# A change to a kernel

A Trainium2 kernel in raw Bass. Each change is traced through the code before it is run; then its result is given, and at the end why.

## The inputs

From the reference program:

~~~python
D_MODEL = 1024
BATCH = 1
SEQ = 256
DEPTH = 1
DEC_BATCH = 1
DEC_SEQ = 1024
PAST_LEN = 128
A_HEADS = 8
A_HEAD_DIM = 64
A_WIDTH = A_HEADS * A_HEAD_DIM
A_CONV = 5
A_CHUNK = 64
B_GROUPS = ((128, 1), (512, 4), (2048, 16))
B_HEADS_PER_GROUP = 4
B_HEADS = B_HEADS_PER_GROUP * len(B_GROUPS)
B_HEAD_DIM = 64
B_WIDTH = B_HEADS * B_HEAD_DIM
B_OUT_WIDTH = B_HEADS_PER_GROUP * B_HEAD_DIM
B_BLOCK = 64
N_EXPERTS = 16
D_EXPERT = 1024
CAPACITY_FACTOR = 2
EPS = 1e-6
NEG = -1e30
SPLIT_POINTS = (3 * A_WIDTH,
                4 * A_WIDTH,
                4 * A_WIDTH + 2 * A_HEADS,
                4 * A_WIDTH + 4 * A_HEADS,
                4 * A_WIDTH + 4 * A_HEADS + 3 * B_WIDTH)
IN_WIDTH = 4 * A_WIDTH + 4 * A_HEADS + 3 * B_WIDTH + 2 * D_MODEL
kernel_name = "hybrid_deltanet_dilated_attn_ec_moe_encoder"
_drawn_inputs = setup_inputs
def setup_inputs(seed: int = 0) -> dict:
    key = jax.random.key(seed)
    ks = jax.random.split(key, 20)
    f32 = jnp.float32
    nrm = lambda k, shape, scale: jax.random.normal(k, shape, f32) * scale
    dt0 = jnp.exp(jax.random.uniform(ks[6], (DEPTH, 2, A_HEADS), f32, math.log(1e-3), math.log(1e-1)))
    return {
        "x_prompt": nrm(ks[0], (BATCH, SEQ, D_MODEL), 1.0),
        "x_sample": nrm(ks[1], (DEC_BATCH, DEC_SEQ, D_MODEL), 1.0),
        "norm_mix": 1.0 + nrm(ks[2], (DEPTH, D_MODEL), 0.02),
        "w_in": nrm(ks[3], (DEPTH, D_MODEL, IN_WIDTH), D_MODEL ** -0.5),
        "conv_w": nrm(ks[4], (DEPTH, A_CONV, 3 * A_WIDTH), A_CONV ** -0.5),
        "a_log": jnp.log(jax.random.uniform(ks[5], (DEPTH, 2, A_HEADS), f32, 1.0, 16.0)),
        "dt_bias": dt0 + jnp.log(-jnp.expm1(-dt0)),
        "a_norm": 1.0 + nrm(ks[7], (DEPTH, A_HEAD_DIM), 0.02),
        "w_proj_a": nrm(ks[8], (DEPTH, A_WIDTH, D_MODEL), A_WIDTH ** -0.5),
        "w_proj_b": nrm(ks[9], (DEPTH, B_OUT_WIDTH, D_MODEL), B_OUT_WIDTH ** -0.5),
        "w_out": nrm(ks[10], (DEPTH, D_MODEL, D_MODEL), D_MODEL ** -0.5),
        "norm_ffn": 1.0 + nrm(ks[11], (DEPTH, D_MODEL), 0.02),
        "w_router": nrm(ks[12], (DEPTH, D_MODEL, N_EXPERTS), D_MODEL ** -0.5),
        "w_gate": nrm(ks[13], (DEPTH, N_EXPERTS, D_MODEL, D_EXPERT), D_MODEL ** -0.5),
        "w_up": nrm(ks[14], (DEPTH, N_EXPERTS, D_MODEL, D_EXPERT), D_MODEL ** -0.5),
        "w_down": nrm(ks[15], (DEPTH, N_EXPERTS, D_EXPERT, D_MODEL), D_EXPERT ** -0.5),
        "norm_final": 1.0 + nrm(ks[16], (D_MODEL,), 0.02),
    }
def setup_inputs(seed=0):
    import zlib
    import numpy as np
    out = dict(_drawn_inputs(seed))
    spreads = {}
    factors = {'norm_mix': 2.969, 'a_norm': 4.656, 'norm_ffn': 3.375, 'norm_final': 2.861}
    for name, (base, spread) in spreads.items():
        noise = np.random.default_rng([zlib.crc32(name.encode()), seed]).standard_normal(out[name].shape)
        drawn = base * np.exp(spread * noise) if base else spread * noise
        out[name] = __import__('jax').numpy.asarray(drawn.astype(out[name].dtype))
    for name, factor in factors.items():
        out[name] = (out[name] * factor).astype(out[name].dtype)
    return out
~~~

## The kernel

This version passes the check below. Parts that the changes do not touch are left out, as marked.

~~~python
from contextlib import ExitStack, contextmanager
from dataclasses import dataclass
import numpy as np
import concourse.bass as bass
from concourse import mybir
ALU = mybir.AluOpType
ACT = mybir.ActivationFunctionType
F32 = mybir.dt.float32
U32 = mybir.dt.uint32
AX = mybir.AxisListType
P = 128
D = 1024
KT = D // P
TS, TP = 1024, 256
T = TS + TP
NT = T // P
# ... lines 17 to 20 left out
A_TILES = 12
NORMED = 8
TURNED_FROM = 4
TOK_COLS = 3360
# ... lines 25 to 27 left out
def signals(nc):
    held = []
    def signal(name):
        held.append(nc.alloc_semaphore(name))
# ... lines 32 to 35 left out
HEADS, HD = 8, 64
CH = 64
STEPS = T // CH
# ... lines 39 to 67 left out
def channel_weights(nc, ctx):
    sb = lambda n, d: ctx.enter_context(nc.sbuf_tensor(n, [P, 2, KT, P], d))
    sem = nc.alloc_semaphore
    return ChannelWeights(sb("ch_w", F32), sb("ch_w_rounded", F32R), sb("ch_w_rest", F32R), [sem(f"ch_w_ready{b}") for b in range(2)], sem("ch_w_rounded"), sem("ch_w_split"),
                          ctx.enter_context(nc.psum_tensor("ch_wide", [P, 2, 2, 512], F32)), sem("ch_proj_done"))
# ... lines 73 to 76 left out
def phase_norm(nc, io, nT, nT_lo, ident, weights, spare):
    with ExitStack() as ctx:
        sb = lambda n, s, d=F32: ctx.enter_context(nc.sbuf_tensor(n, s, d))
        ps = lambda n, s: ctx.enter_context(nc.psum_tensor(n, s, F32))
        sem = ctx.enter_context(signals(nc))
# ... lines 82 to 96 left out
        const_in = sem("p1_const_in")
# ... lines 98 to 105 left out
        with nc.Block() as block:
            @block.sync
            def _(sp):
# ... lines 109 to 119 left out
            def _(pool):
                pool.memset(root_in[:], 1.0).then_inc(root_ready, 1)
            @block.scalar
            def _(act):
# ... lines 124 to 156 left out
            def _(dve):
# ... lines 158 to 189 left out
            def _(pe):
# ... lines 191 to 216 left out
PAD = 64
QK_COLS = PAD + TS + PAD + TP + PAD
GROUPS = (1, 4, 16)
def phase_channels(nc, io, dr, nT, nT_lo, ident, weights, tokens):
    with ExitStack() as ctx:
        sb = lambda n, s, d=F32: ctx.enter_context(nc.sbuf_tensor(n, s, d))
        ps = lambda n, s: ctx.enter_context(nc.psum_tensor(n, s, F32))
        sem = ctx.enter_context(signals(nc))
# ... lines 225 to 270 left out
        with nc.Block() as block:
            @block.sync
            def _(sp):
                def load(c, b):
                    if not early(c, 2):
                        sp.wait_ge(w_split, c - 1)
                    sp.dma_start(wbuf[:, b], io["w_ch"][bass.ds(c, 1)].rearrange("a p k c -> (a p) k c")).then_inc(w_ready[b], 16)
# ... lines 278 to 300 left out
            def _(pool):
# ... lines 302 to 327 left out
            def _(pe):
# ... lines 329 to 382 left out
            def _(act):
# ... lines 384 to 398 left out
                def inverse_norm(c):
# ... lines 400 to 403 left out
                    act.activation(rn[:, 0:TS], aux[:, 0:2, :], ACT.Ln, bias=eps[:]).then_inc(ln_done, 1)
                    act.activation(rn[:, TS + 2:], aux[:, 2, 0:TP], ACT.Ln, bias=eps[:]).then_inc(ln_done, 1)
                    act.wait_ge(ln_done, 2 * c + 2)
                    act.activation(rn[:], rn[:], ACT.Exp, scale=power[:, bass.ds(c, 1)]).then_inc(rn_done, 1)
# ... lines 408 to 457 left out
            def _(dve):
# ... lines 459 to 496 left out
                dve.wait_ge(tokens.loaded, 16)
                dve.tensor_copy(tokens.rounded[:], tokens.whole[:]).then_inc(tokens.rounded_done, 1)
                dve.wait_ge(tokens.rounded_done, 1)
                rest(dve, tokens.rest[:], tokens.whole[:], tokens.rounded[:]).then_inc(tokens.split_done, 1)
GH = 4
WIN = 2 * P
OUT_W = GH * HD + 2 * GH
V_ROWS = QK_COLS
UNIT_HEADS = [2 * (s % 2) + s // 2 for s in range(GH)]
LOADED_AHEAD = 3
# ... lines 507 to 513 stand in the diff
def v_blocks(n):
    low = n if ORDER[n] >= TS // P else n + 1
    return low, low + 1
def bias_of(t, g):
# ... lines 518 to 533 stand in the diff
        s = sb("at_s", [P, 2, GH, WIN])
# ... lines 535 to 547 stand in the diff
        scored = sem("at_scored")
        biased = sem("at_biased")
        low_done = sem("at_low_done")
        exp_done = sem("at_exp_done")
# ... lines 552 to 556 left out
        def places_of(t):
            tile = ORDER[t]
            prompt = tile >= TS // P
            first, n = (TS, TP) if prompt else (0, TS)
# ... lines 561 to 567 left out
                    out.append((rows[phase, at:at + P, :], (slice(0, P), g)))
                else:
                    for x in range(P // length):
                        out.append((rows[tile * (P // length) + x], (slice(x * length, (x + 1) * length), g)))
# ... lines 572 to 578 stand in the diff
                if bias_of(tile, g) not in FIRST_TABLES + OTHER_TABLES:
                    OTHER_TABLES.append(bias_of(tile, g))
# ... lines 581 to 600 stand in the diff
                        sp.wait_ge(weighed, 3 * (t - LOADED_AHEAD + 1))
                    for h, m in enumerate(v_blocks(t)):
                        if t == 0 or m > v_blocks(t - 1)[1]:
                            sp.dma_start(v[:, m % V_RING], vrows[q0 - PAD + h * P:q0 - PAD + h * P + P]).then_inc(v_loaded[m % V_RING], 16)
                def load_tables(t):
                    for n in OTHER_TABLES:
                        if n in [bias_of(ORDER[t], g) for g in range(3)] and not any(n == bias_of(ORDER[x], g) for x in range(t) for g in range(3)):
                            sp.dma_start(distance[:, n], io["att_distance"][n]).then_inc(distance_loaded[n], 16)
                def store(t):
                    for rows, part in places_of(t):
# ... lines 611 to 617 stand in the diff
                        load_tables(t + 1)
                    if t >= LOADED_AHEAD:
                        store(t - LOADED_AHEAD)
                    if t == LOADED_AHEAD:
# ... lines 622 to 629 stand in the diff
                for t in range(NT, NT + LOADED_AHEAD):
                    sp.wait_ge(stored[t % LOADED_AHEAD], stores_before(t))
            @block.gpsimd
            def _(pool):
# ... lines 634 to 644 stand in the diff
                for n in OTHER_TABLES:
                    pool.wait_ge(bias_pool[n], GH)
                inverse.begin(pool, 0)
                inverse.rows(pool, 0, 0, BLK - 1)
# ... lines 649 to 651 left out
            def _(pe):
                def score(u):
                    t, g = u // 3, u % 3
                    pair, at = t // 2, t % 2 * P
                    b = pair % PAIRS_AHEAD
                    pe.wait_ge(qk_loaded[b][g], 32 * (pair // PAIRS_AHEAD + 1))
# ... lines 658 to 663 left out
                def turn(u):
# ... lines 665 to 668 left out
                    for half in range(2):
                        for slot in range(GH):
                            mm = pe.transpose(turned[:, half, slot, :], p[:, u % 3, slot, half * P:(half + 1) * P], ident[:])
                    mm.then_inc(turned_done, 1)
                def weigh(u):
# ... lines 674 to 683 left out
                    for slot, h in enumerate(UNIT_HEADS):
                        for half in range(2):
                            for queries in (slice(0, PAD), slice(PAD, P)):
# ... lines 687 to 698 stand in the diff
                        turn(u - 2)
                keep_busy(pe, scores[:, 0, 0, 0, 0:P], ident, 24)
            @block.scalar
            def _(act):
                def rows_out(u):
                    t, g = u // 3, u % 3
                    act.wait_ge(weighed, u + 1)
                    act.copy(stage[:, t % LOADED_AHEAD, g, 0:GH * HD], values[:, u % 2, 0:GH * HD]).then_inc(row_done, 1)
# ... lines 707 to 711 left out
                def exponentials(u):
# ... lines 713 to 717 left out
                    for slot, h in enumerate(UNIT_HEADS):
                        e = act.activation(p[:, u % 3, slot, :], s[:, u % 2, slot, :], ACT.Exp, scale=-1.0, bias=stage[:, b, g, GH * HD + h:GH * HD + h + 1],
                                           accum_out=stage[:, b, g, GH * HD + GH + h:GH * HD + GH + h + 1])
                    e.then_inc(exp_done, 1)
# ... lines 722 to 728 stand in the diff
                    if 0 <= u - 2 < UNITS:
                        turned_out(u - 2)
                    if u < UNITS:
                        exponentials(u)
            @block.vector
            def _(dve):
                def minima(u):
                    t, g = u // 3, u % 3
                    b = t % LOADED_AHEAD
                    n = bias_of(ORDER[t], g)
                    if n in FIRST_TABLES:
                        dve.wait_ge(bias_act[n], 2)
                        dve.wait_ge(bias_pool[n], GH - 2)
                    else:
                        dve.wait_ge(bias_pool[n], GH)
# ... lines 744 to 746 left out
                    dve.scalar_tensor_tensor(out=s[:, u % 2].rearrange("p h c -> p (h c)"), in0=scores[:, u % 2].rearrange("p a j c -> p (a j c)"), scalar=-HD ** -0.5,
                                             in1=bias[:, n].rearrange("p h c -> p (h c)"), op0=ALU.mult, op1=ALU.add).then_inc(biased, 1)
# ... lines 749 to 763 left out
BIASES = 8
PICKED = ((0, 0), (1, 0), (TS // P - 1, 0), (0, 1), (1, 1), (0, 2), (TS // P, 1), (TS // P, 2))
SLOPES = [float(x) for x in (2.0 ** (-8.0 * np.arange(1, 13) / 12)).astype(np.float32)]
def slope_of(n, slot):
    return SLOPES[PICKED[n][1] * GH + UNIT_HEADS[slot]]
# ... lines 769 to 781 left out
BLK = 32
FAR = (slice(0, BLK), slice(P - BLK, P))
NEAR = (slice(BLK, 2 * BLK), slice(2 * BLK, 3 * BLK))
NH = HEADS
def places(s, prompt):
# ... lines 787 to 790 left out
def scored_at(s):
    return SCORED.index(s)
# ... lines 793 to 800 left out
class TokenWeights:
    def __init__(self, nc, ctx):
        sb = lambda n, s, d=F32: ctx.enter_context(nc.sbuf_tensor(n, s, d))
        self.whole = sb("tk_w", [P, KT, TOK_BLOCK])
        self.rounded = sb("tk_w_rounded_first", [P, KT, TOK_BLOCK], F32R)
        self.rest = sb("tk_w_rest_first", [P, KT, TOK_BLOCK], F32R)
        self.stage = sb("tk_stage_second", [P, NT, TOK_BLOCK])
        self.loaded = nc.alloc_semaphore("tk_w_ready")
# ... lines 809 to 815 stand in the diff
        sem = ctx.enter_context(signals(nc))
        BANKS = 4
        PARTS = 4
        wbuf, w_ready = tokens.whole, tokens.loaded
        w_hi = (tokens.rounded, sb("tk_w_rounded", [P, KT, TOK_BLOCK], F32R))
        w_lo = (tokens.rest, sb("tk_w_rest", [P, KT, TOK_BLOCK], F32R))
        stage = (sb("tk_stage", [P, NT, TOK_BLOCK]), tokens.stage)
        bias = sb("dc_bias", [P, 2, HEADS])
# ... lines 824 to 836 left out
        rows = sb("sc_rows", [P, 2, 2 * NH, CH])
        cols = sb("sc_cols", [P, 2, 5, NH])
# ... lines 839 to 845 left out
        prod = ps("sc_prod", [P, 2, NH, P])
# ... lines 847 to 861 left out
        const_in = sem("sc_const_in")
        qk_loaded = [sem(f"sc_qk_loaded{b}") for b in range(2)]
        rows_loaded = [sem(f"sc_rows_loaded{b}") for b in range(2)]
        laq_stored = [sem(f"sc_laq_stored{b}") for b in range(2)]
        diag_stored = [sem(f"sc_diag_stored{b}") for b in range(2)]
# ... lines 867 to 885 left out
        def due(n, lag):
            return [j for j in range(STEPS) if step_at(j) + lag == n]
        LAQ_STORES = 2
        SLOTS_N = range(GROUP_COUNT + 4)
        part_of = lambda part: slice(part * KT // PARTS, (part + 1) * KT // PARTS)
        with nc.Block() as block:
            @block.sync
            def _(sp):
                def load_weights(c):
                    if c >= 2:
                        sp.wait_ge(w_split, PARTS * (c - 1))
                    sp.dma_start(wbuf[:], io["w_tok"][c]).then_inc(w_ready, 16)
# ... lines 898 to 903 stand in the diff
                            sp.dma_start(dr["proj_tok"][rows, c * TOK_BLOCK:].rearrange("(t p) c -> p t c", p=P), stage[c % 2][:, 2 * pair:2 * pair + 2]).then_inc(last_stored, 16)
                        return
                    for parity in range(2):
# ... lines 907 to 914 left out
                def load_step(j):
                    b, pair = j % 2, j // 2
# ... lines 917 to 927 left out
                    if b == 0:
                        if pair >= 2:
                            sp.wait_ge(prod_done, pair - 1)
                        for d, chunk in enumerate(chunks_of(j)):
                            sp.dma_start(qk[halves[d], pair % 2], dr["qkv_ch"][chunk, :, 0:2 * NH, :]).then_inc(qk_loaded[pair % 2], 16)
                def store_step(j):
                    b = j % 2
                    sp.wait_ge(lt_done, j + 1)
                    for d in range(2):
                        sp.dma_start(dr["diag"][d, j].rearrange("h k r c -> (k r) h c"), diag[side(j, d), b]).then_inc(diag_stored[b], 16)
                        sp.dma_start(dr["off"][j, d], off[far(j, d), b].rearrange("p h c -> p (h c)")).then_inc(diag_stored[b], 16)
                def load_blocks_of(m):
                    for b in range(2):
                        sp.wait_ge(diag_stored[b], 64 * (BATCH // 2) * (m + 1))
# ... lines 942 to 945 left out
                sp.dma_start(bias[:].rearrange("p d h -> p (d h)"), io["dt_bias"].partition_broadcast(P)).then_inc(dc_loaded, 16)
                sp.dma_start(rate[:].rearrange("p d h -> p (d h)"), io["a_log"].partition_broadcast(P)).then_inc(dc_loaded, 16)
                sp.dma_start(tri, io["tri"]).then_inc(dc_loaded, 16)
                sp.dma_start(causal[0][:], io["causal"]).then_inc(const_in, 16)
                for d, half in enumerate(halves):
                    sp.dma_start(causal[1][halves[1 - d]], io["causal"][half, :]).then_inc(const_in, 16)
                for n in SLOTS_N:
# ... lines 953 to 963 left out
                    for s in due(n, 3):
                        if s % BATCH_STRIDE == BATCH_STRIDE - 1 and s != STEPS - 1:
                            load_blocks_of(s // BATCH_STRIDE)
                store_block(TOK_BLOCKS - 1)
# ... lines 968 to 976 stand in the diff
                pool.wait_ge(zeroed, 1)
                for r in (0, PAD + TS, 2 * PAD + TS + TP):
                    pool.dma_start(dr["v_att"][:, r:r + PAD, :].rearrange("g p c -> p g c"), zero).then_inc(pads_built, 16)
                def build_values():
                    pool.wait_ge(stored[0], 32)
                    pool.wait_ge(stored[1], 16)
                    for g_, f in enumerate(GROUPS):
                        for base, at, length in ((PAD, 0, TS), (2 * PAD + TS, TS, TP)):
# ... lines 985 to 987 left out
                def scaled_keys(s):
# ... lines 989 to 991 left out
                    if s >= 2:
                        pool.wait_ge(laq_stored[b], LAQ_STORES * 16 * (s // 2))
                    pool.tensor_tensor(laq[:, b, 3], laq[:, b, 2], rows[:, b, 0:NH, :], ALU.mult).then_inc(kt_scaled, 1)
                    pool.wait_ge(kt_scaled, s + 1)
                    pair = s // 2
                    pool.wait_ge(qk_loaded[pair % 2], 32 * (pair // 2 + 1))
                    pool.tensor_tensor(laq[:, b, 3], laq[:, b, 3], qk[:, pair % 2, NH:, :], ALU.mult).then_inc(kt_done, 1)
# ... lines 999 to 1013 left out
            def _(pe):
# ... lines 1015 to 1038 left out
                def products(pair):
                    b = pair % 2
                    pe.wait_ge(qk_loaded[b], 32 * (pair // 2 + 1))
                    if pair >= 2:
                        pe.wait_ge(lt_done, 2 * pair - 2)
# ... lines 1044 to 1064 left out
            def _(act):
                def copy_out(n):
                    c, t = n // NT, n % NT
                    act.wait_ge(mm_done, n + 1)
                    if t == 0 and c == 1:
                        act.wait_ge(tokens.rows_stored, 32)
# ... lines 1071 to 1075 left out
                def growth(s):
                    b = s % 2
                    act.wait_ge(rows_loaded[b], 64 * (s // 2 + 1))
                    if s >= 2:
                        act.wait_ge(laq_stored[b], LAQ_STORES * 16 * (s // 2))
# ... lines 1081 to 1086 left out
                def store_products(j):
# ... lines 1088 to 1091 left out
                    for d, half in enumerate(halves):
                        act.dma_start(dr["laq"][j][half, :], laq[side(j, d), b, 1:4].rearrange("p k h c -> p (k h c)")).then_inc(laq_stored[b], 16)
                for n in SLOTS_N:
# ... lines 1095 to 1098 left out
                    if n == 10:
# ... lines 1100 to 1102 left out
                        act.activation(tmp, ba[:, :, 0:2, :], ACT.Exp, scale=-1.0).then_inc(a_step, 1)
                        act.activation(rate[:], rate[:], ACT.Exp).then_inc(a_step, 1)
                    if n == 12:
# ... lines 1106 to 1108 left out
                        act.activation(tmp, tmp, ACT.Exp, scale=-1.0).then_inc(a_step, 1)
                        act.wait_ge(a_step, 4)
                        act.activation(tmp, tmp, ACT.Ln, bias=1.0).then_inc(a_step, 1)
# ... lines 1112 to 1121 left out
            def _(dve):
# ... lines 1123 to 1181 left out
                def combine(s):
                    b, pair = s % 2, s // 2
# ... lines 1184 to 1191 left out
                    dve.wait_ge(qk_loaded[pair % 2], 32 * (pair // 2 + 1))
                    dve.scalar_tensor_tensor(out=laq[:, b, 2], in0=qk[:, pair % 2, 0:NH, :], scalar=HD ** -0.5, in1=laq[:, b, 2],
                                             op0=ALU.mult, op1=ALU.mult).then_inc(qt_done, 1)
                    dve.wait_ge(prod_done, pair + 1)
# ... lines 1196 to 1198 left out
                def negated(s):
                    b = s % 2
                    if s >= 2:
                        dve.wait_ge(diag_stored[b], 64 * (s // 2))
# ... lines 1203 to 1213 left out
                for n in SLOTS_N:
# ... lines 1215 to 1225 left out
                    if n == 17:
                        decay_rows()
                        dve.wait_ge(const_in, 48)
# ... lines 1229 to 1243 left out
class BlockInverse:
    def __init__(self, dr, sem, room, name, groups):
        square = lambda a: a.rearrange("p (g r c) -> p g r c", g=groups, c=BLK)
        size = groups * BLOCK
        self.dr, self.groups = dr, groups
        self.u, self.x = square(room[:, 0:size]), square(room[:, size:2 * size])
        self.flat = room[:, size:2 * size]
        self.term = room[:, 2 * size:2 * size + groups * TERMS]
        names = ("loaded", "lowered", "cleared", "ones", "terms", "rows", "turned", "out")
        self.loaded, self.lowered, self.cleared, self.ones, self.terms, self.rows_done, self.turned, self.out = (sem(f"{name}_inverse_{n}") for n in names)
# ... lines 1254 to 1258 left out
    def load(self, engine, first):
        for g in range(self.groups):
            s = first + BATCH * g
            for d, dst in enumerate((self.x, self.u)):
                half = slice(CH * d, CH * d + CH)
                engine.dma_start(dst[half, g], self.dr["diag"][d, s:s + BATCH].rearrange("s h k r c -> (s h k) r c")).then_inc(self.loaded, 16)
# ... lines 1265 to 1272 left out
    def rows(self, engine, n, lo, hi):
        for m in range(lo, hi):
            below, known = slice(m + 1, BLK), slice(0, m + 1)
            shape = [P, self.groups, BLK - 1 - m, m + 1]
# ... lines 1277 to 1280 left out
            engine.tensor_tensor(t, self.u[:, :, below, m:m + 1].to_broadcast(shape), self.x[:, :, m:m + 1, known].to_broadcast(shape), ALU.mult).then_inc(self.terms, 1)
# ... lines 1282 to 1320 left out
def load_columns(engine, dr, cols, loaded):
    by_chunk = dr["cols"].rearrange("(n t) c -> t n c", t=CH)
    engine.dma_start(cols[0:HD].rearrange("p n k h -> p n (k h)"), by_chunk[:, :, 0:COLS]).then_inc(loaded, 16)
    for first, last in ((0, S_STEPS), (S_STEPS, STEPS)):
        engine.dma_start(cols[HD:P, first:last].rearrange("p n k h -> p n (k h)"), by_chunk[:, first:last][:, ::-1, COLS:]).then_inc(loaded, 16)
@dataclass
class EarlyLoads:
# ... lines 1328 to 1333 left out
    cols: object
    spread: object
    const_in: object
# ... lines 1337 to 1348 stand in the diff
        load_attended(engine, dr, self.at[s], self.loaded[s], s)
def early_loads(nc, ctx):
    sb = lambda n, shape: ctx.enter_context(nc.sbuf_tensor(n, shape, F32))
    of = {n: [sb(f"dl_{n}{r}", shape) for r in range(LOADED_EARLY)] for n, shape in DELTA_SHAPES.items()}
    spread = sb("dl_spread", [P, CH])
    cols = sb("dl_cols", [P, STEPS, 5, NH])
    return EarlyLoads(**of, cols=cols, spread=spread, const_in=nc.alloc_semaphore("dl_const_in"),
                      blocks=[nc.alloc_semaphore(f"dl_blocks_in{b}") for b in range(LOADED_EARLY)], loaded=[nc.alloc_semaphore(f"dl_loaded{b}") for b in range(LOADED_EARLY)])
MIXER_STEPS = (4, 7, 10, 13)
FIRST_TILE_STEP = STEPS - 3
def phase_delta(nc, io, dr, ident, begun, load_mixer, first_tile):
    with ExitStack() as ctx:
        sb = lambda n, s, d=F32: ctx.enter_context(nc.sbuf_tensor(n, s, d))
        ps = lambda n, s: ctx.enter_context(nc.psum_tensor(n, s, F32))
        sem = ctx.enter_context(signals(nc))
        ring = lambda name, early: [*early, *(sb(f"dl_{name}{r}", DELTA_SHAPES[name]) for r in range(LOADED_EARLY, RING))]
        at, qk, off, x0, x1, kv = (ring(n, e) for n, e in zip(DELTA_SHAPES, (begun.at, begun.qk, begun.off, begun.x0, begun.x1, begun.kv)))
        cols = begun.cols
# ... lines 1367 to 1370 left out
        prod = sb("dl_prod", [P, NH, BLK])
# ... lines 1372 to 1376 left out
        spread = begun.spread
# ... lines 1378 to 1382 left out
        const_in = begun.const_in
        blocks = [*begun.blocks, *(sem(f"dl_blocks_in{b}") for b in range(LOADED_EARLY, RING))]
        loaded = [*begun.loaded, *(sem(f"dl_loaded{b}") for b in range(LOADED_EARLY, RING))]
# ... lines 1386 to 1389 left out
        prod_out, xt_out, r_out, kept_out, v_out, o_out = (sem(f"dl_{n}_out") for n in ("prod", "xt", "r", "kept", "v", "o"))
# ... lines 1391 to 1393 left out
        with nc.Block() as block:
            @block.sync
            def _(sp):
                def tokens(s, d):
# ... lines 1398 to 1426 left out
                for b in range(RING):
                    sp.wait_ge(stored[b], stores_of(b, STEPS))
            @block.gpsimd
            def _(pool):
                pool.memset(state[:], 0.0).then_inc(state_ready, 1)
                pool.wait_ge(const_in, EarlyLoads.CONSTANTS)
                def prepare(s, b, i):
# ... lines 1434 to 1437 left out
                    pool.tensor_tensor(xt[:, b].rearrange("p h (k c) -> p h k c", c=BLK), x1[b][:].unsqueeze(2).to_broadcast([P, NH, CH // BLK, BLK]),
                                       spread[:].rearrange("p (k c) -> p k c", c=BLK).unsqueeze(1).to_broadcast([P, NH, CH // BLK, BLK]), ALU.mult).then_inc(xt_ready, 1)
# ... lines 1440 to 1449 left out
            def _(pe):
# ... lines 1451 to 1529 left out
            def _(act):
# ... lines 1531 to 1550 left out
            def _(dve):
# ... lines 1552 to 1594 left out
    return dict(causal=f(causal), spread=f(r // BLK == c // BLK))
# ... lines 1596 to 1600 left out
def next_place(nc):
    return -(-nc.sbuf_base // 32) * 32
def shared_weights(nc, ctx, io):
    held_at = next_place(nc)
    held = ctx.enter_context(nc.sbuf_tensor("weights", [P, HELD, KT, PIECE], F32))
# ... lines 1606 to 1610 left out
    rows = lambda w: w.rearrange("(k p) c -> p k c", p=P)
    def load_mixer_first(engine, n):
# ... lines 1613 to 1626 left out
class FirstTile:
    def __init__(self, nc, ctx, held):
        sb = lambda n, s: ctx.enter_context(nc.sbuf_tensor(n, s, F32))
        room = held[:, 6:8].rearrange("p s k c -> p (s k c)")
        width = HEADS * HD
        self.gates = held[:, 3].rearrange("p k c -> p (k c)")
        self.od = room[:, 0:2 * width].rearrange("p (d c) -> p d c", d=2)
        self.z = room[:, 2 * width:3 * width]
        self.sq = room[:, 3 * width:4 * width]
        self.att = room[:, 4 * width:4 * width + 3 * OUT_W].rearrange("p (g c) -> p g c", g=3)
        self.wv = room[:, 6 * width:6 * width + 3 * GH * HD].rearrange("p (g c) -> p g c", g=3)
        self.on = sb("ft_on", [P, width])
        self.ob = sb("ft_ob", [P, GH * HD])
        self.st = sb("ft_st", [P, 128])
        self.again = sb("ft_again", [P, HD])
        self.eps = sb("ft_eps", [P, 1])
        names = ("loaded", "eps", "sum", "sq", "mean", "dm", "silu", "ln", "rstd", "exp", "gated", "on", "weighted")
        self.loaded, self.eps_set, self.summed, self.squared, self.mean, self.dm, self.silu, self.ln, self.rstd, self.exp, self.gate_done, self.on_done, self.weighted_done = (
            nc.alloc_semaphore(f"ft_{n}") for n in names)
    LOADS = 6
    def load(self, sp, io, dr):
        rows = slice(0, P)
        for d in range(2):
            sp.dma_start(self.od[:, d], dr["o_delta"][d, rows, :]).then_inc(self.loaded, 16)
        sp.dma_start(self.z, dr["proj_tok"][rows, Z_AT:Z_AT + HEADS * HD]).then_inc(self.loaded, 16)
        sp.dma_start(self.att.rearrange("p g c -> p (g c)"), dr["att_out"][rows, :]).then_inc(self.loaded, 16)
        sp.dma_start(self.gates, dr["proj_tok"][rows, GATE_AT:GATE_AT + 2 * D]).then_inc(self.loaded, 16)
        sp.dma_start(self.again[:], io["a_norm"].partition_broadcast(P)).then_inc(self.loaded, 16)
# ... lines 1655 to 1660 left out
    def scale(self, pool):
# ... lines 1662 to 1719 left out
class Routing:
    def __init__(self, nc, ctx):
        sb = lambda n, s, d=F32: ctx.enter_context(nc.sbuf_tensor(n, s, d))
        self.sample_idx = sb("rt_sample_idx", [CAP_S, EXPERTS], U32)
        self.gang_idx = sb("rt_gang_idx", [GANG * CAP_P, GANGS], U32)
        self.quarter_idx = sb("rt_quarter_idx", [QUARTERS * CAP_P, EXPERTS], U32)
        self.gain_s = sb("rt_gain_s", [CAP_S, EXPERTS])
        self.gain_p = sb("rt_gain_p", [QUARTERS * CAP_P, EXPERTS])
def phase_merge(nc, io, dr, ident, weights, weights_ready, rest_ready, load_rest, load_ahead, first_tile, routing, held_at):
    with ExitStack() as ctx:
        sb = lambda n, s, d=F32: ctx.enter_context(nc.sbuf_tensor(n, s, d))
        ps = lambda n, s: ctx.enter_context(nc.psum_tensor(n, s, F32))
        sem = ctx.enter_context(signals(nc))
# ... lines 1733 to 1798 left out
        with nc.Block() as block:
            @block.sync
            def _(sp):
                def load(t):
                    b, r = t % 2, slice(t * P, t * P + P)
                    if t >= 2:
                        sp.wait_ge(S["on_done"], t - 1)
                        sp.wait_ge(S["ob_done"], t - 1)
                    for d in range(2):
                        sp.dma_start(od[:, b, d], dr["o_delta"][d, r, :]).then_inc(inputs[b], 16)
                    sp.dma_start(z[:, b], dr["proj_tok"][r, Z_AT:Z_AT + NH_D]).then_inc(inputs[b], 16)
                    sp.dma_start(att[:, b].rearrange("p g c -> p (g c)"), dr["att_out"][r, :]).then_inc(inputs[b], 16)
                    if t >= 3:
                        sp.wait_ge(S["mixed"], 2 * (t - 2))
                    sp.dma_start(gates[:, t % 3], dr["proj_tok"][r, GATE_AT:GATE_AT + 2 * D]).then_inc(gates_in[t % 3], 16)
# ... lines 1814 to 1845 left out
            def _(pool):
# ... lines 1847 to 1899 left out
            def _(pe):
# ... lines 1901 to 2073 left out
            def _(act):
# ... lines 2075 to 2165 left out
            def _(dve):
# ... lines 2167 to 2237 left out
                def normed(t):
# ... lines 2239 to 2394 left out
PIECE = 2 * P
# ... lines 2396 to 2399 left out
HELD = 8
# ... lines 2401 to 2406 left out
def phase_experts(nc, io, dr, ident, held, w_loaded, routing, y):
    with ExitStack() as ctx:
        sb = lambda n, s, d=F32: ctx.enter_context(nc.sbuf_tensor(n, s, d))
        ps = lambda n, s: ctx.enter_context(nc.psum_tensor(n, s, F32))
        sem = ctx.enter_context(signals(nc))
# ... lines 2412 to 2442 left out
        at = lambda e, n: NP * e + n
# ... lines 2444 to 2465 left out
        with nc.Block() as block:
            @block.sync
            def _(sp):
# ... lines 2469 to 2488 left out
            def _(pool):
# ... lines 2490 to 2523 left out
            def _(pe):
# ... lines 2525 to 2623 left out
            def _(act):
# ... lines 2625 to 2653 left out
                def rows_out(e):
# ... lines 2655 to 2659 left out
                    act.activation(yp[:], yp_acc[:, 0], ACT.Copy, scale=gain_p[:, e:e + 1]).then_inc(y_out, 1)
# ... lines 2661 to 2709 left out
            def _(dve):
# ... lines 2711 to 2796 left out
def layer(nc, io, y):
    dram = lambda n, s, d=F32: nc.dram_tensor(n, s, d, kind="Internal").ap()
    dr = dict(
        qkv_ch=dram("qkv_ch", [STEPS, HD, A_TILES * P // HD, CH]), qkv_tok=dram("qkv_tok", [T, A_TILES * P]),
        qk_att=dram("qk_att", [A_TILES * P, QK_COLS]), proj_tok=dram("proj_tok", [T, TOK_COLS]),
        cols=dram("cols", [T, 2 * COLS]), rows=dram("rows", [2, STEPS, 2 * HEADS, CH]),
        v_att=dram("v_att", [3, V_ROWS, GH * HD]), att_out=dram("att_out", [T, 3 * OUT_W]),
# ... lines 2804 to 2809 stand in the diff
                tokens = TokenWeights(nc, token_ctx)
                with ExitStack() as ctx:
# ... lines 2812 to 2818 stand in the diff
            with ExitStack() as merge_ctx:
# ... lines 2820 to 2826 stand in the diff
def constants():
    i = np.arange(P)
    same = i[:, None] // CH == i[None] // CH
    tri = np.stack([same & (i[:, None] <= i[None]), same & (i[:, None] >= i[None]), same], 1)
    power = np.zeros((P, A_TILES))
    power[:, :2 * NH * HD // P] = -0.5
    f = lambda a: np.ascontiguousarray(a, np.float32)
    return dict(ident=f(np.eye(P)), tri=f(tri), norm_power=f(power), headsum=f(same), att_distance=f(attention_distances()), **delta_constants())
def expert_pieces(a):
    tiles = lambda w: w.reshape(EXPERTS, KT // 2, 2, P, -1).transpose(0, 1, 3, 2, 4)
    gate, up, down = (tiles(a[f"w_{kind}"][0]) for kind in ("gate", "up", "down"))
    paired = np.stack([gate.reshape(*gate.shape[:4], 2, 4, P), up.reshape(*up.shape[:4], 2, 4, P)], 6)
    first = paired.transpose(0, 4, 1, 2, 3, 5, 6, 7).reshape(EXPERTS, KT, P, KT, PIECE)
    return np.concatenate([first, down.reshape(EXPERTS, KT // 2, P, KT, PIECE)], 1)
def laid_out(inputs):
    a = {n: np.asarray(v) for n, v in inputs.items()}
# ... lines 2843 to 2858 left out
def kernel(**inputs):
# ... lines 2860 to 2863 left out
    io = {n[3:]: nc.dram_tensor(n, a.shape, mybir.dt.from_np(a.dtype), kind="ExternalInput").ap() for n, a in arrays.items()}
# ... lines 2865 to 2868 left out
~~~

## The check

Each version is built for the chip and then run in the instruction-level simulator with its race detector on. The run must end, and the outputs must be finite and agree with the reference within bounds. A version can fail by a data race, a semaphore race, a deadlock, NaN or inf, wrong values, a read of memory that it has not written, or a refusal by the build. The simulator fills memory that was never written with NaN and refuses most reads of bytes that still belong to an earlier tile.

## Change 1, to the kernel above

~~~diff
--- before.py
+++ after.py
@@ -507,7 +507,6 @@
 PAIRS_AHEAD = 2
 UNITS = 3 * NT
 MIXER_AT = (4, 5, 6)
-BEGUN_AT = (7, 8)
 ORDER = (*range(TS // P, NT), *range(TS // P))
 V_RING = 5
 V_BLOCKS = NT + 2
@@ -518,16 +517,36 @@
     if t >= TS // P:
         return (0 if t == TS // P else 2, 6, 7)[g]
     return ((0 if t == 0 else 2 if t == TS // P - 1 else 1), 3 + t % 2, 5)[g]
+FIRST_TABLES = [bias_of(ORDER[0], g) for g in range(3)]
+EARLY_AT = 195008
+def first_column(t):
+    return P * ORDER[t] + PAD + (PAD if ORDER[t] >= TS // P else 0)
+class FirstPair:
+    SHAPES = dict(q=[P, PAIRS_AHEAD, 3, 2, 2 * P], k=[P, PAIRS_AHEAD, 3, 2, WIN + P], distance=[P, 3, WIN])
+    def __init__(self, nc):
+        self.qk_loaded = [nc.alloc_semaphore(f"first_pair_qk_loaded{g}") for g in range(3)]
+        self.distance_loaded = [nc.alloc_semaphore(f"first_pair_distance_loaded{g}") for g in range(3)]
+    def load(self, nc, sp, io, dr):
+        at, places = EARLY_AT, {}
+        for n, shape in self.SHAPES.items():
+            places[n] = nc.alloc_sbuf_tensor_at(f"first_pair_{n}", shape, F32, offset=at)
+            at += 4 * int(np.prod(shape[1:]))
+        for g in range(3):
+            sp.dma_start(places["distance"][:, g], io["att_distance"][FIRST_TABLES[g]]).then_inc(self.distance_loaded[g], 16)
+            self.load_group(sp, dr, places["q"], places["k"], 0, g, self.qk_loaded[g])
+    @staticmethod
+    def load_group(sp, dr, q, k, pair, g, loaded):
+        rows, q0, b = dr["qk_att"].rearrange("(s g p) c -> p s g c", s=2, p=P), first_column(2 * pair), pair % PAIRS_AHEAD
+        sp.dma_start(q[:, b, g], rows[:, 0, 2 * g:2 * g + 2, q0:q0 + 2 * P]).then_inc(loaded, 16)
+        sp.dma_start(k[:, b, g], rows[:, 1, 2 * g:2 * g + 2, q0 - PAD:q0 - PAD + WIN + P]).then_inc(loaded, 16)
 def keep_busy(pe, bank, ident, count):
     for _ in range(count):
         pe.matmul(bank, ident[:], ident[:], start=True, stop=True)
-def phase_attention(nc, io, dr, ident, spare, begun, load_mixer_first):
+def phase_attention(nc, io, dr, ident, spare, begun, load_mixer_first, first_pair):
     with ExitStack() as ctx:
         sb = lambda n, s, d=F32: ctx.enter_context(nc.sbuf_tensor(n, s, d))
         ps = lambda n, s: ctx.enter_context(nc.psum_tensor(n, s, F32))
         sem = ctx.enter_context(signals(nc))
-        q = sb("at_q", [P, PAIRS_AHEAD, 3, 2, 2 * P])
-        k = sb("at_k", [P, PAIRS_AHEAD, 3, 2, WIN + P])
         v = sb("at_v", [P, V_RING, 3, GH * HD])
         distance = spare[:, HELD - 1].rearrange("p k c -> p (k c)").rearrange("p (n c) -> p n c", n=BIASES)
         bias = sb("at_bias", [P, BIASES, GH, WIN])
@@ -535,13 +554,16 @@
         p = sb("at_p", [P, 3, GH, WIN])
         pt = spare[:, 3].rearrange("p k c -> p (k c)").rearrange("p (b a h c) -> p b a h c", b=2, a=2, h=GH)
         stage = sb("at_stage", [P, LOADED_AHEAD, 3, OUT_W])
+        gap = sb("at_gap", [P, (EARLY_AT - next_place(nc)) // 4])
+        q, k, first_distance = (sb(f"at_{n}", shape) for n, shape in FirstPair.SHAPES.items())
         scores = ps("at_scores", [P, 2, 2, 2, WIN])
         turned = ps("at_turned", [P, 2, GH, P])
         values = ps("at_values", [P, 2, 512])
         inverse = BlockInverse(dr, sem, spare[:, 4:7].rearrange("p s k c -> p (s k c)")[:, 0:BlockInverse.room(LATE_GROUPS)], "at", LATE_GROUPS)
-        qk_loaded = [[sem(f"at_qk_loaded{b}_{g}") for g in range(3)] for b in range(PAIRS_AHEAD)]
+        qk_loaded = [first_pair.qk_loaded, *([sem(f"at_qk_loaded{b}_{g}") for g in range(3)] for b in range(1, PAIRS_AHEAD))]
         v_loaded = [sem(f"at_v_loaded{r}") for r in range(V_RING)]
-        distance_loaded = [sem(f"at_distance_loaded{n}") for n in range(BIASES)]
+        distance_loaded = [first_pair.distance_loaded[FIRST_TABLES.index(n)] if n in FIRST_TABLES else sem(f"at_distance_loaded{n}") for n in range(BIASES)]
+        table = lambda n: first_distance[:, FIRST_TABLES.index(n)] if n in FIRST_TABLES else distance[:, n]
         bias_act = [sem(f"at_bias_act{n}") for n in range(BIASES)]
         bias_pool = [sem(f"at_bias_pool{n}") for n in range(BIASES)]
         stored = [sem(f"at_stored{b}") for b in range(LOADED_AHEAD)]
@@ -572,7 +594,6 @@
             return out
         def stores_before(t):
             return sum(16 * len(places_of(x)) for x in range(t % LOADED_AHEAD, t, LOADED_AHEAD))
-        FIRST_TABLES = [bias_of(ORDER[0], g) for g in range(3)]
         OTHER_TABLES = []
         for tile in ORDER:
             for g in range(3):
@@ -581,20 +602,12 @@
         with nc.Block() as block:
             @block.sync
             def _(sp):
-                rows = dr["qk_att"].rearrange("(s g p) c -> p s g c", s=2, p=P)
                 vrows = dr["v_att"].rearrange("g r c -> r g c")
-                def first_column(t):
-                    return P * ORDER[t] + PAD + (PAD if ORDER[t] >= TS // P else 0)
                 def load_pair(pair):
-                    b, q0 = pair % PAIRS_AHEAD, first_column(2 * pair)
                     if pair >= PAIRS_AHEAD:
                         sp.wait_ge(scored, 6 * (pair - PAIRS_AHEAD + 1))
                     for g in range(3):
-                        if pair == 0:
-                            n = FIRST_TABLES[g]
-                            sp.dma_start(distance[:, n], io["att_distance"][n]).then_inc(distance_loaded[n], 16)
-                        sp.dma_start(q[:, b, g], rows[:, 0, 2 * g:2 * g + 2, q0:q0 + 2 * P]).then_inc(qk_loaded[b][g], 16)
-                        sp.dma_start(k[:, b, g], rows[:, 1, 2 * g:2 * g + 2, q0 - PAD:q0 - PAD + WIN + P]).then_inc(qk_loaded[b][g], 16)
+                        FirstPair.load_group(sp, dr, q, k, pair, g, qk_loaded[pair % PAIRS_AHEAD][g])
                 def load_values(t):
                     q0 = first_column(t)
                     if t >= LOADED_AHEAD:
@@ -611,7 +624,7 @@
                         sp.wait_ge(row_done, 3 * t + part[1] + 1)
                         sp.dma_start(rows, stage[part[0], t % LOADED_AHEAD, part[1], :]).then_inc(stored[t % LOADED_AHEAD], 16)
                 for t in range(NT):
-                    if t % 2 == 0:
+                    if t % 2 == 0 and t:
                         load_pair(t // 2)
                     load_values(t)
                     if t + 1 < NT:
@@ -622,8 +635,14 @@
                         inverse.load(sp, BATCH * TOKEN_BATCHES)
                     if t in MIXER_AT:
                         load_mixer_first(sp, MIXER_AT.index(t))
-                    if t in BEGUN_AT:
-                        begun.start(sp, io, dr, BEGUN_AT.index(t))
+                    if t == 2:
+                        begun.load_constants(sp, io, dr)
+                        begun.load_blocks(sp, dr, 0)
+                    if t == 6:
+                        begun.load_operands(sp, dr, 0)
+                    if t == 9:
+                        begun.load_blocks(sp, dr, 1)
+                        begun.load_operands(sp, dr, 1)
                 store(NT - 3)
                 store(NT - 2)
                 store(NT - 1)
@@ -634,11 +653,11 @@
                 for n in FIRST_TABLES:
                     pool.wait_ge(distance_loaded[n], 16)
                     for slot in range(2, GH):
-                        pool.tensor_scalar(bias[:, n, slot, :], distance[:, n], slope_of(n, slot), None, ALU.mult).then_inc(bias_pool[n], 1)
+                        pool.tensor_scalar(bias[:, n, slot, :], table(n), slope_of(n, slot), None, ALU.mult).then_inc(bias_pool[n], 1)
                 for n in OTHER_TABLES:
                     pool.wait_ge(distance_loaded[n], 16)
                     for slot in range(GH):
-                        pool.tensor_scalar(bias[:, n, slot, :], distance[:, n], slope_of(n, slot), None, ALU.mult).then_inc(bias_pool[n], 1)
+                        pool.tensor_scalar(bias[:, n, slot, :], table(n), slope_of(n, slot), None, ALU.mult).then_inc(bias_pool[n], 1)
                 for n in FIRST_TABLES:
                     pool.wait_ge(bias_act[n], 2)
                     pool.wait_ge(bias_pool[n], GH - 2)
@@ -687,12 +706,11 @@
                                 mm = pe.matmul(values[queries, u % 2, h * HD:(h + 1) * HD], pt[:, u % 2, half, slot, queries], v[:, blocks[half] % V_RING, g, h * HD:(h + 1) * HD],
                                                start=(half == 0), stop=(half == 1))
                     mm.then_inc(weighed, 1)
-                keep_busy(pe, values[:, 0, 0:P], ident, 12)
                 for u in range(UNITS + 3):
                     if u < UNITS:
                         score(u)
                     if u < 2:
-                        keep_busy(pe, values[:, 0, 0:P], ident, 8)
+                        keep_busy(pe, values[:, 0, 0:P], ident, 12)
                     if 0 <= u - 3:
                         weigh(u - 3)
                     if 0 <= u - 2 < UNITS:
@@ -722,7 +740,7 @@
                 for n in FIRST_TABLES:
                     act.wait_ge(distance_loaded[n], 16)
                     for slot in range(2):
-                        act.activation(bias[:, n, slot, :], distance[:, n], ACT.Copy, scale=slope_of(n, slot)).then_inc(bias_act[n], 1)
+                        act.activation(bias[:, n, slot, :], table(n), ACT.Copy, scale=slope_of(n, slot)).then_inc(bias_act[n], 1)
                 for u in range(UNITS + 3):
                     if 0 <= u - 3:
                         rows_out(u - 3)
@@ -809,7 +827,7 @@
         self.rounded_done = nc.alloc_semaphore("tk_w_first_rounded")
         self.split_done = nc.alloc_semaphore("tk_w_first_split")
         self.rows_stored = nc.alloc_semaphore("ch_rows_stored")
-def phase_tokens(nc, io, dr, nT, nT_lo, ident, tokens):
+def phase_tokens(nc, io, dr, nT, nT_lo, ident, tokens, first_pair):
     with ExitStack() as ctx:
         sb = lambda n, s, d=F32: ctx.enter_context(nc.sbuf_tensor(n, s, d))
         ps = lambda n, s: ctx.enter_context(nc.psum_tensor(n, s, F32))
@@ -898,6 +916,11 @@
                 def store_block(c):
                     if c == TOK_BLOCKS - 1:
                         for pair in range(NT // 2):
+                            if pair == NT // 2 - 1:
+                                for b in range(2):
+                                    sp.wait_ge(laq_stored[b], LAQ_STORES * 16 * STEPS // 2)
+                                    sp.wait_ge(diag_stored[b], 64 * STEPS // 2)
+                                first_pair.load(nc, sp, io, dr)
                             for parity in range(2):
                                 sp.wait_ge(copied[parity], NT // 2 * c + pair + 1)
                             rows = slice(2 * pair * P, 2 * (pair + 1) * P)
@@ -968,9 +991,6 @@
                 for b in range(2):
                     sp.wait_ge(stored[b], 16 * len(range(b, TOK_BLOCKS - 1, 2)))
                 sp.wait_ge(last_stored, 16 * NT // 2)
-                for b in range(2):
-                    sp.wait_ge(laq_stored[b], LAQ_STORES * 16 * STEPS // 2)
-                    sp.wait_ge(diag_stored[b], 64 * STEPS // 2)
             @block.gpsimd
             def _(pool):
                 pool.memset(zero, 0.0).then_inc(zeroed, 1)
@@ -1337,12 +1357,13 @@
     blocks: list
     loaded: list
     CONSTANTS = 16 * 4
-    def start(self, engine, io, dr, s):
-        if s == 0:
-            engine.dma_start(self.spread[:], io["spread"]).then_inc(self.const_in, 16)
-            load_columns(engine, dr, self.cols, self.const_in)
+    def load_constants(self, engine, io, dr):
+        engine.dma_start(self.spread[:], io["spread"]).then_inc(self.const_in, 16)
+        load_columns(engine, dr, self.cols, self.const_in)
+    def load_blocks(self, engine, dr, s):
         load_across(engine, dr, self.off[s], self.x0[s], self.blocks[s], s)
         load_inverse(engine, dr, self.x1[s], self.blocks[s], s)
+    def load_operands(self, engine, dr, s):
         for d in range(2):
             load_tokens(engine, dr, self.kv[s], self.loaded[s], s, d)
         load_queries_keys(engine, dr, self.qk[s], self.loaded[s], s)
@@ -2804,6 +2825,7 @@
         laq=dram("laq", [STEPS, P, 3 * NH * CH]), off=dram("off", [STEPS, 2, BLK, NH * BLK]), diag=dram("diag", [2, STEPS, NH, CH // BLK, BLK, BLK]), blocks=dram("blocks", [2, 2, STEPS, NH, CH // BLK, BLK, BLK]),
         o_delta=dram("o_delta", [2, T, NH * HD]), x2=dram("x2", [T, D]), hn=dram("hn", [T, D]),
     )
+    first_pair = FirstPair(nc)
     with nc.sbuf_tensor("identity", [P, P], F32) as ident:
         with nc.sbuf_tensor("normed", [P, KT, T], F32R) as normed, nc.sbuf_tensor("normed_rest", [P, KT, T], F32R) as normed_lo:
             with ExitStack() as token_ctx:
@@ -2812,7 +2834,7 @@
                     weights = channel_weights(nc, ctx)
                     phase_norm(nc, io, normed, normed_lo, ident, weights, tokens.stage)
                     phase_channels(nc, io, dr, normed, normed_lo, ident, weights, tokens)
-                phase_tokens(nc, io, dr, normed, normed_lo, ident, tokens)
+                phase_tokens(nc, io, dr, normed, normed_lo, ident, tokens, first_pair)
         with ExitStack() as ctx:
             mixer, mixer_ready, load_mixer_first, load_mixer, mixer_rest_ready, load_mixer_rest, held, held_at, w_loaded, load_expert = shared_weights(nc, ctx, io)
             routing = Routing(nc, ctx)
@@ -2820,7 +2842,7 @@
                 first_tile = FirstTile(nc, merge_ctx, held)
                 with ExitStack() as delta_ctx:
                     begun = early_loads(nc, delta_ctx)
-                    phase_attention(nc, io, dr, ident, held, begun, load_mixer_first)
+                    phase_attention(nc, io, dr, ident, held, begun, load_mixer_first, first_pair)
                     phase_delta(nc, io, dr, ident, begun, load_mixer, first_tile)
                 phase_merge(nc, io, dr, ident, mixer, mixer_ready, mixer_rest_ready, load_mixer_rest, load_expert, first_tile, routing, held_at)
             phase_experts(nc, io, dr, ident, held, w_loaded, routing, y)
~~~

### Trace

1. Hunks in order.
- `BEGUN_AT` removed.
- `FIRST_TABLES` and `first_column` move to module level. New `EARLY_AT = 195008`. New class `FirstPair` with six semaphores and SBUF tensors `first_pair_q`, `first_pair_k`, `first_pair_distance` placed by `alloc_sbuf_tensor_at`.
- `phase_attention`: `at_q` and `at_k` now come after a filler `at_gap`, with new `at_distance`. `qk_loaded[0]` and three `distance_loaded` entries are the `FirstPair` semaphores. `table(n)` picks the source.
- Sync engine: `load_pair(0)` is skipped, and `begun.start` is split over t = 2, 6, 9.
- Pool and ACT bias products read `table(n)`.
- PE: `keep_busy` counts change on `values[:, 0, 0:P]`.
- `phase_tokens`: the `laq_stored` and `diag_stored` waits move into `store_block`, followed by `first_pair.load`.
- `EarlyLoads.start` becomes three methods, and `layer` passes `first_pair`.

2. Sizes. q is 2·3·2·256·4 = 12288 bytes, k is 2·3·2·384·4 = 18432 bytes, distance is 3·256·4 = 3072 bytes. The ranges are q 195008–207296, k 207296–225728, distance 225728–228800. The Trainium skill, "SBUF — State Buffer", gives 224 KiB = 229376 bytes per partition, so 576 bytes remain. Whether the 16 KiB descriptor scratch lies below these addresses is not printed. `next_place` uses `nc.sbuf_base` as an absolute offset, which fits a scratch at the bottom. Space in `phase_attention`: two 30720-byte tensors moved, and 3072 bytes plus the gap were added. The gap must be positive, and its sum needs `DELTA_SHAPES`, which is left out.

3. Do the addresses match? `next_place` rounds to 32 bytes and 195008 = 32·6094. The gap ends at 195008, and every size is a multiple of 32. So `at_q`, `at_k` and `at_distance` follow in `SHAPES` order at the same offsets as the `first_pair_*` tensors. The bytes coincide.

4. Semaphore counts. ORDER = (8, 9, 0, …, 7), so `FIRST_TABLES` = bias_of(8, g) = 0, 6, 7.
- `load` gives each `distance_loaded` +16 and each `qk_loaded[0][g]` +32.
- `score` waits `32 * (pair // PAIRS_AHEAD + 1)`: pair 0 needs 32 on b = 0, pair 1 needs 32 on b = 1, pair 2 needs 64, pair 4 needs 96.
- `load_pair(2)` waits `scored >= 6`, so its increments come after all waits for 32 have passed. `load_pair(4)` waits `scored >= 18`.
- The `FirstPair` semaphores are allocated outside `signals`, so no phase clearing touches them. Whether the semaphores suffice with six more held throughout cannot be counted from the printed lines.
The counts agree.

5. Who writes the bytes, under which name, before the first read? The writes are `sp.dma_start(places["distance"][:, g], …)` and `load_group(sp, dr, places["q"], places["k"], 0, g, …)`, all into tensors named `first_pair_*`. The first reads are `pool.tensor_scalar(bias[:, n, slot, :], table(n), …)` and the ACT `Copy` of `table(n)`, where `table(0)` is `first_distance[:, 0]`, the tensor `at_distance`. Nothing writes `at_distance` under that name anywhere in the diff, since `load_tables` only fills `distance[:, n]` for `OTHER_TABLES`. Slot b = 0 of `at_q` and `at_k` is first written under those names at t = 4 by `load_pair(2)`, but pair 0 scores read it at u = 0. The simulator refuses most reads of bytes that still belong to an earlier tile, and by name these bytes were last written through `first_pair_distance`.

6. Does the passing code show the same hand-over across names? The existing cross-phase buffers (`tokens.whole`, `begun.*`, `held`) are single tensors allocated outside both phases and passed by handle. Only `held_at`, handed to `phase_merge`, hints at address aliasing, and its use is left out. Nothing printed closes step 5. The read of `at_distance` is met on every schedule, at the first bias product.

7. Do the early writes land on live buffers of `phase_tokens`? Live at that time: `ident` 512 bytes, `normed` and `normed_rest` 8·1280·4 = 40960 bytes each, three first weights, `tokens.stage`, two more weights and `tk_stage`. `TOK_BLOCK` is left out. With `TOK_COLS = 3360` and three blocks implied by `stored[0] >= 32`, `stored[1] >= 16` plus the last block, a four-block split gives 840 columns, and five weights of 8·840·4 = 26880 bytes plus two stages of 33600 bytes would not fit beside 82432 bytes. So the block is narrower, the count of blocks is larger, and the pool waits cover only the first three stores. The total cannot be formed. The moved waits suggest that the range overlaps the `sc_*` buffers allocated last (`laq`, `qk`, `diag`, `off`).

8. Do the moved waits order those buffers? They are `laq_stored[b] >= 2·16·20/2 = 320` and `diag_stored[b] >= 64·10 = 640`, the final counts. All `laq`, `diag` and `off` stores have landed before the early load. Readers of `qk`, `rows` and `cols` for step 19 feed `laq`, and the store waits (left out) presumably chain them. A `BlockInverse` with `TOKEN_BATCHES` runs in this phase, and its room is not printed; if it lies above 195008, these waits do not cover it. A race here is possible and unproven.

9. Deadlock from the moved waits? `store_block(TOK_BLOCKS - 1)` is called after the `SLOTS_N` loop, so every `store_step` is already issued on SP. The `laq` stores come from ACT's `store_products`, which waits on nothing SP issues later. The waits only moved ahead of the last `proj_tok` store. They are still executed once, so the phase end keeps them.

10. Source data. `qk_att` is written in `phase_channels`, whose block ended before `phase_tokens`. The early DMAs are never waited on inside `phase_tokens`, so they may be in flight across the block end. Their readers wait on their semaphores in `phase_attention`. First column for pair 0: 128·8 + 128 = 1152, k spans 1088–1472, and `QK_COLS` = 1472. In bounds.

11. Earlier `begun` loads. `load_blocks(0)` at t = 2 reads the inverse of step 0 from `dr["blocks"]`, and `inverse.load` of the late batches is issued only at t = 3. Step 0 belongs to the batches inverted in `phase_tokens` if `BATCH * TOKEN_BATCHES` exceeds 1, so its data exists by then. Step 1 moves later, from t = 8 to t = 9. `const_in` still totals 1 + 3 DMAs = 64 = `CONSTANTS`, and the `blocks` and `loaded` totals are unchanged.

12. `keep_busy` writes `values[:, 0, 0:P]` at u = 0, 1 with `start=True`, before `weigh(0)` at u = 3, whose first half starts with `start=True`. ACT reads `values` only after `weighed`. No collision arises.

13. Weighing. The counts, bounds and waits close. The riskiest access is the read of `at_distance`, `at_q` and `at_k`, whose bytes were written only under the `first_pair_*` names in an earlier phase. It occurs on every schedule, and no printed line writes those names first. A possible overlap race in `phase_tokens` would come earlier but depends on an unprinted layout, and a build refusal of the overlapping placement is less likely. The forecast is a refused read of bytes belonging to another tile, with a pass as the main alternative if ownership follows the address written last.

Verdict before the run: it reads memory that it has not written, or goes out of bounds (chance of passing: 36 in 100).

### Result

The version read memory that it had not written, or went out of bounds.

~~~text
RuntimeError: Attempt to read data for sbuf tensor at_distance (id: 84) accessed memory that's potentially conflicting with
  - first_pair_distance_2961 (line 532, 
~~~

## Trying a fix

Step 5 found this: the message refuses a read through `at_distance` (id 84) of bytes held by `first_pair_distance_2961`, placed at line 532; the rest is cut. `phase_attention` must use the loaded handles themselves, for `at_q` and `at_k` too, and still keep its stack below `EARLY_AT`.

~~~diff
--- before.py
+++ after.py
@@ -529,4 +529,5 @@
     def load(self, nc, sp, io, dr):
         at, places = EARLY_AT, {}
+        self.places = places
         for n, shape in self.SHAPES.items():
             places[n] = nc.alloc_sbuf_tensor_at(f"first_pair_{n}", shape, F32, offset=at)
@@ -555,6 +556,6 @@
         pt = spare[:, 3].rearrange("p k c -> p (k c)").rearrange("p (b a h c) -> p b a h c", b=2, a=2, h=GH)
         stage = sb("at_stage", [P, LOADED_AHEAD, 3, OUT_W])
-        gap = sb("at_gap", [P, (EARLY_AT - next_place(nc)) // 4])
-        q, k, first_distance = (sb(f"at_{n}", shape) for n, shape in FirstPair.SHAPES.items())
+        assert next_place(nc) <= EARLY_AT
+        q, k, first_distance = (first_pair.places[n] for n in FirstPair.SHAPES)
         scores = ps("at_scores", [P, 2, 2, 2, WIN])
         turned = ps("at_turned", [P, 2, GH, P])
~~~

Loads, `load_pair`, the bias products and the scores now use one tensor per range, so owner and reader agree. Addresses and semaphore counts stay as they were. The range is no longer reserved on the stack: a later allocation in a left-out line could reach it, though the freed gap lies before it. The overlap with live buffers of `phase_tokens` and later reuse of the range remain possible hidden faults. A pass is more likely than not. Chance of passing: 77 in 100.

The patched version passed the check.

The run confirms that a single tensor for DMA and readers ends the refusal. The message as printed names only `at_distance`; no refusal came for `q` and `k` after the patch either. Bytes, waits and data stay the same, so the patch quiets an ownership check and alters nothing that the program does (not run on a chip). The early load is kept. Given up is the stack's reservation of the range: the assert bounds only what is allocated before it, and nothing printed guards later allocations.

## Why change 1 failed

The rule is the check's own: most reads of bytes that still belong to an earlier tile are refused, and the run shows that an equal address under a new tensor does not inherit them. Before the change, writer and readers shared the view `distance` of `spare`, and `at_q` and `at_k`. By the code, the addresses coincide and the waits precede the reads, so only the checker objects (chip not run).

The trace in hindsight. Step 5 decided it. One figure in step 2 is false: `at_q` and `at_k` are not two 30720-byte tensors but 12288 and 18432 bytes, 30720 together; nothing later rests on it. Step 6 rested on the left-out use of `held_at`; steps 7 and 8 on the unprinted `TOK_BLOCK` and layout, with "presumably chain them" a guess; step 9 on the left-out waits of `store_products`; step 11 on `BATCH * TOKEN_BATCHES`. Step 13 says too much of `at_q` and `at_k`: only slot 0 is read with no earlier write under those names, since `load_pair(1)` writes slot 1 through them. That the build went through settles the doubts on space and semaphore count, and the message confirms, for the distance table, that the ranges of step 3 overlap. The possible race of step 8 concerns addresses and waits that the patched version keeps, and the simulator reported none there.

To carry over. When a load moves into an earlier phase, check that the later phase reads through the same tensor handle that the DMA wrote; a second allocation at an equal SBUF offset is a different tensor to the simulator, and most reads through it of bytes not yet written through it are refused while they still belong to the first.
